# A change to a kernel

A Trainium2 kernel in raw Bass. Each change is traced through the code before it is run; then its result is given, and at the end why.

## The inputs

From the reference program:

~~~python
D_MODEL = 1024
BATCH = 1
SEQ = 1024
DEPTH = 1
N_META = 16
SSD_HEAD_DIM = 64
SSD_INNER = D_MODEL
SSD_HEADS = SSD_INNER // SSD_HEAD_DIM
SSD_GROUPS = 2
SSD_STATE = 128
SSD_CONV = 4
CHUNK = 128
SB_HEAD_DIM = 64
SB_WIDTH = D_MODEL
SB_HEADS = SB_WIDTH // SB_HEAD_DIM
Q_BLOCK = 128
MIX_WIDTH = SSD_INNER + SB_WIDTH
D_FF = 256 * ((8 * D_MODEL // 3 + 255) // 256)
FFN_CONV = 3
EPS = 1e-6
XBC_WIDTH = SSD_INNER + 2 * SSD_GROUPS * SSD_STATE
OFF_Z = 0
OFF_XBC = OFF_Z + SSD_INNER
OFF_DT = OFF_XBC + XBC_WIDTH
OFF_Q = OFF_DT + SSD_HEADS
OFF_K = OFF_Q + SB_WIDTH
OFF_V = OFF_K + SB_WIDTH
IN_COLS = OFF_V + SB_WIDTH
D_MIX = D_MODEL
NORM_EPS = 1e-6
GLA_HEADS = 4
GLA_DK = 64
GLA_DV = 128
GLA_KW = GLA_HEADS * GLA_DK
GLA_VW = GLA_HEADS * GLA_DV
GLA_GATE_RANK = 16
GLA_TAU = 16.0
GLA_CHUNK = 64
RWKV_HEAD = 64
RWKV_W = D_MIX - GLA_VW
RWKV_HEADS = RWKV_W // RWKV_HEAD
RWKV_DECAY_RANK = 64
RWKV_A_RANK = 64
RWKV_GN_EPS = 64e-5
GLA_IN = sum(GLA_SPLITS)
def setup_inputs(seed=0):
    out = dict(first_inputs(seed))
    for name, value in second_inputs(seed + 1).items():
        if name != "x":
            out[name + "_2"] = value
    return out
def setup_inputs(seed=0):
    import zlib
    import numpy as np
    out = dict(_drawn_inputs(seed))
    spreads = {}
    factors = {'ssd_conv_b': 5.757,
     'ffn_conv_b': 8.0,
     'gla_gate_bias_2': 5.15,
     'gla_norm_w_2': 4.399,
     'rwkv_w_up_2': 5.16,
     'rwkv_a0_2': 6.796,
     'rwkv_k_k_2': 15.944,
     'rwkv_k_a_2': 3.761,
     'rwkv_ln_w_2': 4.801,
     'rwkv_ln_b_2': 22.3}
    for name, (base, spread) in spreads.items():
        noise = np.random.default_rng([zlib.crc32(name.encode()), seed]).standard_normal(out[name].shape)
        drawn = base * np.exp(spread * noise) if base else spread * noise
        out[name] = __import__('jax').numpy.asarray(drawn.astype(out[name].dtype))
    for name, factor in factors.items():
        out[name] = (out[name] * factor).astype(out[name].dtype)
    return out
~~~

## The kernel

This version passes the check below. Parts that the changes do not touch are left out, as marked.

~~~python
from contextlib import ExitStack
import math
import concourse.bass as bass
from concourse import mybir
F32 = mybir.dt.float32
F16 = mybir.dt.float16
BF16 = mybir.dt.bfloat16
U32 = mybir.dt.uint32
ALU = mybir.AluOpType
ACT = mybir.ActivationFunctionType
P = 128
D = 1024
DB = D // P
SEQ, META = 1024, 16
T = META + SEQ
BANK = 512
# ... lines 17 to 29 left out
WSCALE = 64.0
SLOTS = 2
F0 = META - 2
FT = (T - F0) // NT
# ... lines 34 to 47 left out
class Phase(ExitStack):
# ... lines 49 to 53 left out
    def semaphore(self, name):
# ... lines 55 to 78 left out
def col(S, name, i=0, n=1):
    at, _ = _COLS[name]
    return S.cols[:, at + i:at + i + n]
def dcol(S, name, b, per=1, j=0):
# ... lines 83 to 86 left out
def linear_buffers(nc, ctx, w, first, kb, tag, side="left", parts=1, raw=None, like=None):
    L = Names()
    L.parts = parts
    L.w, L.first, L.kb, L.fetched, L.slots_cut = w, first, kb, False, 0
    if like is not None and raw is None:
        raw = like.raw
    L.raw = raw if raw is not None else ctx.enter_context(nc.sbuf_tensor(f"wraw_{tag}", [P, SLOTS, kb * P], F32, side=side))
    L.hi = like.hi if like is not None else ctx.enter_context(nc.sbuf_tensor(f"whi_{tag}", [P, SLOTS, kb * P], F16, side=side))
    L.lo = like.lo if like is not None else ctx.enter_context(nc.sbuf_tensor(f"wlo_{tag}", [P, SLOTS, kb * P], F16, side=side))
    L.landed = [ctx.semaphore(f"w_landed{s}_{tag}") for s in range(SLOTS)]
    L.cut = ctx.semaphore(f"w_cut_{tag}")
    L.step = ctx.semaphore(f"w_cut_step_{tag}")
    L.products = ctx.semaphore(f"products_{tag}")
    L.emptied = ctx.semaphore(f"psum_emptied_{tag}")
# ... lines 101 to 104 left out
    L.fetched = True
def stream_weights(sp, L, nb, then=None):
# ... lines 107 to 118 left out
def cut_first(nc, S, pool, L, slots=SLOTS):
    for s in range(L.slots_cut, slots):
        step = Chain(pool, L.step, 2 * s)
# ... lines 122 to 125 left out
    L.slots_cut = slots
# ... lines 127 to 129 left out
        step = Chain(pool, L.step, i * (2 * SLOTS) + 2 * s, alone=S)
# ... lines 131 to 140 left out
def products(nc, pe, L, xs, banks, first, nb, nt=NT, tb=TB, t0=0, after=None, ready=None, between=None):
# ... lines 142 to 186 left out
def fm(ap, nt=NT):
    return ap.rearrange("p (n t) -> p n t", n=nt)
def norm_cut(nc, ctx, tag, src, g, kb, width, hi, lo, side="right"):
    N = Names()
    N.src, N.g, N.kb, N.width, N.hi, N.lo = src, g, kb, width, hi, lo
    N.rs = ctx.enter_context(nc.sbuf_tensor(f"rs_{tag}", [P, width], F32, side=side))
    N.ysd, N.used, N.cut, N.cut_v = (ctx.semaphore(f"{n}_{tag}") for n in ("ys", "y_high", "y_cut", "y_cut_v"))
# ... lines 194 to 203 left out
        dve.wait_ge(N.cut_v, sum(by_vector(a) for a in range(b + 1)))
    elif b >= 0:
        dve.wait_ge(N.cut, sum(not by_vector(a) for a in range(b + 1)))
# ... lines 207 to 229 left out
def start_phase(nc, S, A, L, N, ahead):
    h = S.z[:, :, 0:TW]
    with Phase(nc) as ctx:
        raw = ctx.enter_context(nc.sbuf_tensor("xbc_raw", [P, SLOTS, CONV - 1 + TW], F32))
        acc = ctx.enter_context(nc.sbuf_tensor("xbc_acc", [P, SLOTS, TW], F32))
        sem = lambda n: ctx.semaphore(n)
# ... lines 236 to 244 left out
        (loaded, filled, preset, padded, zeroed, copied, conv, conv_step, silu, squared, added, summed, log, root, evicted) = (sem(n) for n in (
            "params_loaded", "masks_filled", "ones_set", "x_padded", "conv_zeroed", "raw_copied", "conv_done", "conv_step", "silu_done",
            "h_squared", "h_added", "h_summed", "h_log", "h_root", "first_evicted"))
        landed = [sem(f"h_landed{k}") for k in range(DB)]
# ... lines 249 to 478 left out
def ssd_phase(nc, S, L, Lq):
    QUADS, QH = 4, 4
    with Phase(nc) as ctx:
        sb = lambda n, shape: ctx.enter_context(nc.sbuf_tensor(n, shape, F32))
        sem = lambda n: ctx.semaphore(n)
# ... lines 484 to 507 left out
        with nc.Block() as block:
# ... lines 509 to 680 left out
            def _(act):
                def place(g):
                    b, n = g // NT, g % NT
                    act.wait_ge(s_lin, g + 1)
                    nc.scalar.activation(S.z[:, b, n * TB:(n + 1) * TB], lin_ps(g), ACT.Copy, scale=1.0 / WSCALE).then_inc(s_out, 1)
# ... lines 686 to 770 left out
            def _(dve):
# ... lines 772 to 835 left out
                for c in range(NCH):
# ... lines 837 to 847 left out
                    now = gated_by(c - 1)
# ... lines 849 to 878 left out
        self.keys = META + P * self.j
# ... lines 880 to 896 left out
def attention_phase(nc, S, L, Lo, N, qs, ks, v, zacc):
    with Phase(nc) as ctx:
        sem = lambda n: ctx.semaphore(f"att_{n}")
        sb = lambda n, shape, dt=F32: ctx.enter_context(nc.sbuf_tensor(f"att_{n}", shape, dt))
# ... lines 901 to 909 left out
        (s_lin, s_out, s_z, s_keep, s_one, s_scan, s_steps, s_turn, s_copied, s_pv, s_o, s_more, s_stashed) = (sem(n) for n in (
            "lin", "out", "z", "keep", "one", "scan", "v_steps", "turn", "copied", "pv", "o", "more", "stashed"))
# ... lines 912 to 923 left out
        flat = S.ps[:, :, :].rearrange("p a n -> p (a n)")
# ... lines 925 to 945 left out
        with nc.Block() as block:
# ... lines 947 to 1030 left out
            def _(pe):
# ... lines 1032 to 1049 left out
                def scores(n):
# ... lines 1051 to 1055 left out
                    keys = [[x[half(a), t.k0:T] for x in k16[t.p % 2]] for a in range(2)]
# ... lines 1057 to 1113 left out
            def _(act):
                def place(g):
                    b, n = g // NT, g % NT
                    p, kind = b // 3, b % 3
                    w = min(TB, T - n * TB)
                    act.wait_ge(s_lin, g + 1)
                    if kind == 0:
                        if p >= 2:
                            act.wait_ge(s_z, NSTEP * (p - 1))
                        out = (q16[p % 2][0] if p < PAIRS else qs[0])[:, n * TB:n * TB + w]
                    else:
                        if kind == 2 and p >= 1:
                            act.wait_ge(s_steps, p)
                        x = v if kind == 2 else k16[p % 2][0] if p < PAIRS else ks[0]
                        if p == PAIRS:
                            out = x[:, n * TB:n * TB + w]
                    if kind and p < PAIRS:
                        out = backward(x, n)
                    nc.scalar.activation(out, lin_ps(g)[:, 0:w], ACT.Copy, scale=1.0 / WSCALE).then_inc(s_out, 1)
# ... lines 1133 to 1234 left out
            def _(dve):
# ... lines 1236 to 1283 left out
                def scan(n, a):
# ... lines 1285 to 1327 left out
def linear_phase(nc, S, L, xs, nb, out, nt=NT, tb=TB, t0=0, plus=None, after=None, silu=None, norm=None, norm_from=0):
    banks = lambda s: S.ps[:, nt * s:nt * s + nt, :]
# ... lines 1330 to 1415 left out
def link(ctx, tag, w, src, add, hi, lo, post_g, pre_g, buf, r=0):
    C = Names()
    C.w, C.src, C.add, C.hi, C.lo, C.post_g, C.pre_g, C.r = w, src, add, hi, lo, post_g, pre_g, r
    C.buf = buf
    (C.summed, C.ln, C.root, C.made, C.added, C.sq, C.acc, C.x, C.high, C.low) = (
        ctx.semaphore(f"{n}_{tag}") for n in ("summed", "ln", "root", "made", "added", "sq", "acc", "x", "high", "low"))
    return C
def link_root(nc, S, act, C, i, kb):
    act.wait_ge(C.summed, 2 * C.r + i + 1)
    rs = C.buf.rs[i]
    nc.scalar.activation(rs, C.buf.sums(i), ACT.Ln, scale=1.0 / (kb * P), bias=S.eps[:, 0:1]).then_inc(C.ln, 1)
    act.wait_ge(C.ln, 2 * C.r + i + 1)
    nc.scalar.activation(rs, rs, ACT.Exp, scale=-0.5).then_inc(C.root, 1)
# ... lines 1429 to 1458 left out
def link_sum(nc, S, pe, C, i, of=None):
# ... lines 1460 to 1462 left out
def out_phase(nc, S, A, L, Lu, N, y1, early, hs, acc):
    x = S.xhi, S.xlo
    with Phase(nc) as ctx:
        sem = lambda n: ctx.semaphore("o_" + n)
        sb = lambda n, shape: ctx.enter_context(nc.sbuf_tensor("out_" + n, shape, F32))
        ys = sb("y", [P, 4, FW])
        sq, sq2, t, rs, acc2 = sb("sq", [P, NT, FT]), sb("sq2", [P, 2, FT]), sb("t", [P, 4, FT]), sb("rs", [P, 2, FT]), sb("acc2", [P, FT])
        N.y = [ys[:, j, :] for j in range(4)]
        sqz = hs[:, 0:NT, :].rearrange("p a n -> p (a n)")
        s_zsq, s_zacc, s_zsum, s_zln, s_zroot, s_whi, s_cut, s_pr, s_sq, s_acc, s_h = (sem(n) for n in (
# ... lines 1473 to 1487 left out
        buf.rs, buf.sq, buf.acc, buf.t = [rs[:, i, :] for i in range(2)], [sq2[:, i, :] for i in range(2)], acc2[:, :], [t[:, i, :] for i in range(4)]
        buf.sums = lambda i: S.ps[:, 6 + i, 0:FT]
        C = link(ctx, "mix", FT, None, None, None, None, "mix_post_g", "ffn_pre_g", buf)
# ... lines 1491 to 1654 left out
                    nc.vector.scalar_tensor_tensor(part_of("lo", i), raw_of(i), WSCALE, part_of("hi", i), ALU.mult, ALU.subtract).then_inc(s_cut, 1)
# ... lines 1656 to 1719 left out
    hi, lo = (x[:, s, j * P:(j + 1) * P] for x in (L.hi, L.lo))
    xhi, xlo = (x[:, j, F0 + n * FT:F0 + (n + 1) * FT] for x in (S.xhi, S.xlo))
    out = psum_tn(S, s)[:, n, 0:FT]
    nc.tensor.matmul(out, hi, xhi, start=(j == 0), stop=False)
    nc.tensor.matmul(out, hi, xlo, start=False, stop=False)
    return nc.tensor.matmul(out, lo, xhi, start=False, stop=(j == DB - 1))
PLAIN = 4
WINO = FFB - PLAIN
SPLITS = ("A11", "A12", "A22", "S1", "S2", "S3", "S4")
# ... lines 1729 to 1740 left out
def ffn_up_phase(nc, S, L, Ld, hs, ssq, rows, parked_z):
    last, last_x = slice(2 * FT, FW), slice(F0 + 2 * FT, T)
    with Phase(nc) as ctx:
        sb = lambda n, shape=(P, FW), dt=F32: ctx.enter_context(nc.sbuf_tensor(n, list(shape), dt))
        sem = lambda n: ctx.semaphore("ffn_" + n)
        raw, acc = sb("gate_raw"), sb("gate_conv")
# ... lines 1747 to 1754 left out
        s16 = [sb(f"s_{n}", (P, 4, BANK), F16) for n in ("hi", "lo")]
# ... lines 1756 to 1765 left out
        buf.rs, buf.sq, buf.acc = [third(raw, 0), third(raw, 1)], [third(acc, 0), third(acc, 1)], third(raw, 2)
# ... lines 1767 to 1769 left out
        C = link(ctx, "mix_last", FT, lambda k: S.z[:, k, last_x], lambda k: hs[:, k, :], lambda k: S.xhi[:, k, last_x], lambda k: S.xlo[:, k, last_x],
                 "mix_post_g", "ffn_pre_g", buf)
        s_zero, s_raw, s_step, s_conv, s_gelu, s_f, s_fhi, s_flo = (sem(n) for n in ("zero", "raw", "step", "conv", "gelu", "f", "hi", "lo"))
# ... lines 1773 to 1775 left out
        s_hi, s_lo = ({n: sem(f"{n}_{part}") for n in SPLITS} for part in ("hi", "lo"))
# ... lines 1777 to 1790 left out
        with nc.Block() as block:
# ... lines 1792 to 1828 left out
            def _(pool):
                def low_part(b):
                    s = b % SLOTS
                    pool.wait_ge(s_whigh, b - SLOTS + 1)
                    nc.gpsimd.tensor_tensor(L.lo[:, s, :], L.raw[:, s, :], L.hi[:, s, :], ALU.subtract).then_inc(L.cut, 1)
# ... lines 1834 to 2083 left out
            def _(dve):
# ... lines 2085 to 2090 left out
                def t_differences(r):
                    e, j = divmod(r, DB // 2)
                    now = temps_of(r)
# ... lines 2094 to 2204 left out
    buf.rs, buf.acc = [rows[0]] * 2, rows[1]
    buf.sq, buf.t = [rows[2], rows[3]], [rows[4], rows[5], rows[2], rows[3]]
# ... lines 2207 to 2213 left out
def ffn_down_phase(nc, S, A, Lz, Ld, L, down, ssq, parked_h, s_parked_h, parked_z):
    with Phase(nc) as ctx:
        sem = lambda n: ctx.semaphore("d_" + n)
        raw, whi, wlo = (ctx.enter_context(nc.sbuf_tensor(n + "_down", [P, SLOTS, SEQ], dt)) for n, dt in (("raw", F32), ("whi", F16), ("wlo", F16)))
        sq = ctx.enter_context(nc.sbuf_tensor("down_sq", [P, 2, BANK], F32))
        rows = [x[:, :, :].rearrange("p a n -> p (a n)").bitcast(F32) for x in (S.f_hi[1], S.f_lo[1])]
        row = lambda i: rows[i // 3][:, (i % 3) * BANK:(i % 3 + 1) * BANK]
        s_whi, s_cut, s_pr, s_sq, s_acc, s_zb = (sem(n) for n in ("whi", "cut", "products", "sq", "acc", "z_back"))
# ... lines 2222 to 2383 left out
        S.f_hi, S.f_lo = ((kept[i], rest[i], other[i]) for i in range(2))
# ... lines 2385 to 2389 left out
        S.xhi, S.xlo = x
# ... lines 2391 to 2394 left out
SUB = 64
NSUB = SEQ // SUB
NUNIT = SEQ // P
GLA_HEADS = 4
GLA_TAU = 16.0
GLA_DK_SCALE = 64 ** -0.5
GLR, GQ, GK, GV, GG, GLA_B = 0, 1, 3, 5, 9, 13
RWKV_P = 4
RWKV_H = 2 * RWKV_P
MIXED = 12
# ... lines 2405 to 2407 left out
R0, GLA0 = 1, 1 + 3 * RWKV_P
G0 = GLA0 + GLA_B
SECOND_B = G0 + RWKV_P
UNIT0 = GLA0 + GV + GLA_HEADS
# ... lines 2412 to 2414 left out
def second_masks(nc, S, pool, s_set):
    step = Chain(pool, s_set)
# ... lines 2417 to 2421 left out
        last = nc.gpsimd.memset(S.same[half, half], 1.0)
    step(last)
    nc.gpsimd.tensor_tensor(S.incl2[:, :], S.same[:, :], S.upper[:, :], ALU.mult)
    nc.gpsimd.tensor_tensor(S.eye2[:, :], S.ident[:, 0:HD], S.ident[:, HD:P], ALU.add)
    step(nc.gpsimd.memset(S.scan[:, :], 1.0))
    nc.gpsimd.memset(S.scan[:, :].rearrange("p (c t) -> p c t", t=SUB)[:, :, 0:1], 0.0)
def second_in_phase(nc, S, A, L, W, D, plast, ssq, parked_h, s_parked_h, s_set, first_unit, s_first):
    with Phase(nc) as ctx:
        sem = lambda n: ctx.semaphore("si_" + n)
# ... lines 2431 to 2436 stand in the diff
        wa, d = W[:, 6, :], W[:, 7, :]
        kk, a_ = (lambda b: W[:, 8 + b % 2, :]), (lambda b: W[:, 10 + b % 2, :])
        sg, ep, en, em, t, rkr, sq, cum = (W[:, 12 + i, :] for i in range(8))
# ... lines 2440 to 2442 left out
        y = four(flat[:, SUB * SUB:2 * SUB * SUB])
# ... lines 2444 to 2452 left out
        gsq_flat = ssq[:, 0:GLA_HEADS * P]
        gsq = gsq_flat.rearrange("p (h n) -> p h n", n=P)
# ... lines 2455 to 2463 stand in the diff
        s_tp, s_tok, s_gs, s_gam, s_ds, s_st, s_o, s_oc, s_gsq, s_ss, s_ssc = (sem("g" + n) for n in (
            "tp", "tok", "scores", "am", "ds", "st", "o", "oc", "sq", "ss", "ssc"))
        banks = lambda i: S.ps[:, 2 * (i % 2):2 * (i % 2) + 2, :]
# ... lines 2467 to 2478 left out
        units_of = lambda j: (j - UNIT0, j - UNIT0 - 1, j - UNIT0 - 2)
        there = lambda c: 0 <= c < NUNIT
        def place(i):
            if i == 0:
                return wa
            if i < GLA0:
                return ub((i - R0) // 3, (i - R0) % 3)
            if i < G0:
                return W[:, i - GLA0, :]
            return hb(i - G0)
        K_, R_, V_ = range(3)
        with nc.Block() as block:
            @block.sync
            def _(sp):
# ... lines 2493 to 2511 left out
                for i in range(SLOTS, SECOND_B):
                    if i == 2 * SLOTS:
                        sp.wait_ge(C.added, DB)
# ... lines 2515 to 2522 left out
                    if i == 18:
                        sp.wait_ge(s_asb, RWKV_P * 4 * 16)
                        sp.wait_ge(s_parked[RWKV_P - 1], PARKS * 16)
                        sp.dma_start(flat[:, 0:SUB * SUB], D.a.rearrange("c r h n -> (c r h) n")).then_inc(s_at, 16)
                    if i == G0 + 1:
                        sp.wait_ge(s_inv, 1)
                        sp.dma_start(D.y.rearrange("c r h n -> (c r h) n"), flat[:, SUB * SUB:2 * SUB * SUB]).then_inc(s_y, 16)
# ... lines 2530 to 2533 left out
                sp.wait_ge(s_lin, SECOND_B)
                sp.dma_start(first_unit, D.units[0]).then_inc(s_first, 16)
# ... lines 2536 to 2551 stand in the diff
                    if b >= 1:
                        pool.wait_ge(s_parked[b - 1], PARKS * 16)
                    nc.gpsimd.tensor_tensor(kap, kk(b), em, ALU.mult).then_inc(s_pool, 1)
                    if b + 1 < RWKV_P:
                        nc.gpsimd.tensor_tensor(kk(b), kk(b), a_(b), ALU.mult).then_inc(s_pool, 1)
                        pool.wait_ge(s_pool, 2 * b + 2)
                        nc.gpsimd.tensor_tensor(bt, kk(b), en, ALU.mult).then_inc(s_fin, 1)
                    else:
                        pool.wait_ge(s_kn, b + 2)
# ... lines 2561 to 2575 stand in the diff
                    hi, lo = (x[:, i % SLOTS, j * P:(j + 1) * P] for x in (L.hi, L.lo))
                    xhi, xlo = (x[:, j, cols] for x in (S.xhi, S.xlo))
                    out = banks(i)[:, cols.start // BANK, cols.start % BANK:(cols.stop - 1) % BANK + 1]
# ... lines 2579 to 2581 left out
                def narrow(i):
                    pe.wait_ge(L.cut, i + 1)
                    pe.wait_ge(s_out, i - SLOTS + 1)
                    groups = P // GROUP
                    for n in range(2):
                        for j0 in range(0, DB, groups):
                            for w, x in ((L.hi, S.xhi), (L.hi, S.xlo), (L.lo, S.xhi)):
                                for a in range(groups):
                                    j = j0 + a
                                    last = nc.tensor.matmul(banks(i)[a * GROUP:(a + 1) * GROUP, n, :], w[:, i % SLOTS, j * P:j * P + GROUP],
                                                            x[:, j, n * BANK:(n + 1) * BANK], start=(j0 == 0 and w is L.hi and x is S.xhi),
# ... lines 2593 to 2598 stand in the diff
                    pe.wait_ge(L.cut, i + 1)
                    pe.wait_ge(s_out, i - SLOTS + 1)
# ... lines 2601 to 2605 left out
                    last.then_inc(s_lin, 1)
                def first_linears():
# ... lines 2608 to 2610 left out
                    for at, end in ((0, BANK), (BANK, SEQ - LAST), (SEQ - LAST, SEQ)):
                        for i in range(SLOTS):
# ... lines 2613 to 2616 left out
                            if end == SEQ:
                                last.then_inc(s_lin, 1)
                            if i == 0 and end == SEQ - LAST:
                                link_sum(nc, S, pe, C, 1)
                def low_ranks(b):
                    if b == 0:
                        pe.wait_ge(s_up, 16)
                        pe.wait_ge(s_tanh, 1)
# ... lines 2625 to 2627 left out
                    for n in range(2):
                        cols = slice(n * BANK, (n + 1) * BANK)
                        nc.tensor.matmul(xw[:, n, :], up[0:HD, b * P:(b + 1) * P], wa[0:HD, cols], start=True, stop=True)
                        last = nc.tensor.matmul(xa[:, n, :], up[HD:P, b * P:(b + 1) * P], wa[HD:P, cols], start=True, stop=True)
                    last.then_inc(s_x, 1)
                def by_head(out, x, done_):
                    for n in range(2):
                        last = nc.tensor.matmul(out[:, n, :], S.same[:, :], x[:, n * BANK:(n + 1) * BANK], start=True, stop=True)
                    last.then_inc(done_, 1)
                def removal(b):
                    pe.wait_ge(s_fin, b + 1)
                    pe.wait_ge(s_pool, 2 * b + 1)
                    if b + 1 < RWKV_P:
                        pe.wait_ge(s_a, b + 2)
# ... lines 2642 to 2649 left out
                    last.then_inc(s_ab, 1)
                def unit_turns(c):
                    pe.wait_ge(s_gv, 9)
                    pe.wait_ge(s_out, GLA0 + GV + GLA_HEADS)
# ... lines 2654 to 2692 left out
                def amid(j):
                    c, before, _ = units_of(j)
# ... lines 2695 to 2702 left out
                def behind(j):
                    c, before, _ = units_of(j)
# ... lines 2705 to 2709 left out
                for i in range(SECOND_B + 1):
# ... lines 2711 to 2722 left out
                    elif kind == 1:
                        if b < RWKV_P:
                            pe.wait_ge(s_sq, b + 1)
                            pe.wait_ge(s_sg, b + 1)
                            by_head(sums, sq, s_sum)
                        if b >= 1:
                            removal(b - 1)
                    else:
# ... lines 2731 to 2733 left out
                        by_head(bsum, rkr, s_bon)
                    if i == GLA0 + 2:
                        pe.wait_ge(s_out, GLA0 + GLR + 1)
# ... lines 2737 to 2742 left out
                        last.then_inc(s_g, 1)
                    behind(i)
            @block.scalar
# ... lines 2746 to 2755 stand in the diff
                    if i == 0:
                        pass
                    elif i < GLA0:
                        b = (i - R0) // 3
                        if b >= 2:
                            act.wait_ge(s_parked[b - 2], PARKS * 16)
                    elif i == GLA0:
                        act.wait_ge(s_parked[2], PARKS * 16)
                    elif i == GLA0 + GK:
                        act.wait_ge(s_parked[3], PARKS * 16)
                        act.wait_ge(s_am, RWKV_P)
                    elif i >= GLA0 + GG:
# ... lines 2768 to 2774 stand in the diff
                        act.wait_ge(s_parked_h, 3 * 16)
                    act.wait_ge(s_x, b + 1)
                    if b >= 1:
                        act.wait_ge(s_em, b)
                    nc.scalar.activation(fm(sg, 2), xw, ACT.Sigmoid, bias=col(S, "rwkv_w0_2", b)).then_inc(s_sg, 1)
                    if b >= 2:
                        act.wait_ge(s_fin, b - 1)
                    nc.scalar.activation(fm(a_(b), 2), xa, ACT.Sigmoid, bias=col(S, "rwkv_a0_2", b)).then_inc(s_a, 1)
                    act.wait_ge(s_kk, b + 1)
                    if b >= 1:
                        act.wait_ge(s_kn, b)
                    nc.scalar.activation(sq, kk(b), ACT.Square).then_inc(s_sq, 1)
                def decays(b):
# ... lines 2788 to 2792 left out
                    nc.scalar.activation(ep, cum, ACT.Exp, scale=-DECAY).then_inc(s_ex, 1)
                    nc.scalar.activation(en, cum, ACT.Exp, scale=DECAY).then_inc(s_ex, 1)
                    act.wait_ge(s_em, b + 1)
                    nc.scalar.activation(em, em, ACT.Exp, scale=-DECAY).then_inc(s_ex, 1)
                    act.wait_ge(s_max, b + 1)
                    nc.scalar.activation(sq, sq, ACT.Ln).then_inc(s_ln, 1)
                    act.wait_ge(s_ln, b + 1)
# ... lines 2800 to 2816 left out
                for j in range(SECOND_B + 2):
# ... lines 2818 to 2824 left out
                    if 1 <= j <= SECOND_B:
                        empty(j - 1)
                    if j == 1:
                        act.wait_ge(s_mixed, 1)
                        nc.scalar.activation(wa[0:HD, :], wa[0:HD, :], ACT.Tanh).then_inc(s_tanh, 1)
# ... lines 2830 to 2834 left out
                    if j == GLA0 + 4:
                        act.wait_ge(s_gv, 2)
                        nc.scalar.activation(low, low, ACT.Exp).then_inc(s_exps, 1)
                        act.wait_ge(s_exps, 1)
                        nc.scalar.activation(low, low, ACT.Ln, bias=1.0).then_inc(s_ga, 1)
                    if j == GLA0 + 5:
# ... lines 2841 to 2843 left out
                    if j == GLA0 + 6:
                        act.wait_ge(s_gv, 7)
                        nc.scalar.activation(low, low, ACT.Exp).then_inc(s_ga, 1)
                    if there(c):
                        unit_sums_out(c)
# ... lines 2849 to 2864 stand in the diff
                    if b >= 1:
                        dve.wait_ge(s_asb, 64 * b)
                    nc.vector.tensor_tensor(asb, S.ps[:, 6:8, :].rearrange("p a (c n) -> p a c n", n=SUB),
                                            S.excl[:, :].unsqueeze(1).unsqueeze(1).to_broadcast([P, 2, NUNIT, SUB]), ALU.mult).then_inc(s_am, 1)
                def key_steps(b):
# ... lines 2870 to 2873 left out
                    nc.vector.tensor_scalar(kk(b), ub(b, K_), col(S, "rwkv_k_k_2", b), None, ALU.mult).then_inc(s_kk, 1)
                    dve.wait_ge(s_sg, b + 1)
                    if b >= 1:
                        dve.wait_ge(s_ex, 3 * b)
                        dve.wait_ge(s_fin, b)
                    nc.vector.tensor_tensor_scan(cum, S.scan[:, :], sg, 0.0, ALU.mult, ALU.add).then_inc(s_cum, 1)
                    dve.wait_ge(s_cum, b + 1)
                    nc.vector.tensor_tensor(em, cum, sg, ALU.subtract).then_inc(s_em, 1)
                def receptance_steps(b):
                    dve.wait_ge(s_sum, b + 1)
                    nc.vector.tensor_scalar(fm(sq, 2), sums, 1e-24, None, ALU.max).then_inc(s_max, 1)
                    if b >= 1:
                        removal_out(b - 1)
                    dve.wait_ge(s_a, b + 1)
                    step(nc.vector.tensor_scalar(t, a_(b), -1.0, col(S, "rwkv_k_a_2", b), ALU.add, ALU.mult))
                    step(nc.vector.scalar_tensor_tensor(t, t, 1.0, ub(b, K_), ALU.add, ALU.mult))
                    if b >= 1:
                        dve.wait_ge(s_bon, b)
                    nc.vector.scalar_tensor_tensor(rkr, ub(b, R_), col(S, "rwkv_r_k_2", b), t, ALU.mult, ALU.mult).then_inc(s_rkr, 1)
                def value_steps(b):
                    dve.wait_ge(s_ex, 3 * b + 3)
# ... lines 2895 to 2898 left out
                    dve.wait_ge(s_rs, b + 1)
                    nc.vector.tensor_tensor(kk(b), kk(b), sq, ALU.mult).then_inc(s_kn, 1)
                    dve.wait_ge(s_bon, b + 1)
                    if b >= 1:
                        dve.wait_ge(s_parked[b - 1], PARKS * 16)
                    nc.vector.tensor_tensor(fm(bonus, 2), bsum, fm(ub(b, V_), 2), ALU.mult).then_inc(s_bn, 1)
                    if b + 1 == RWKV_P:
# ... lines 2906 to 2911 stand in the diff
                        if j == 2 + 3 * b:
                            key_steps(b)
# ... lines 2914 to 2919 left out
                def diag(base, j0, j1, i0, i1):
                    both = flat[:, base:base + 2 * STEP].rearrange("p (s r) -> p s r", s=2)[:, :, 0:HALF * SUB]
                    return both.rearrange("p s (j i) -> p s j i", i=SUB)[:, :, j0:j1, i0:i1]
                solve = Chain(dve, s_solve, 1)
                def substitute(n0, n1):
                    if n0 == 1:
                        dve.wait_ge(s_at, 16)
                        dve.wait_ge(s_solve, 1)
                        solve(nc.vector.tensor_scalar(diag(Y, 0, HALF, 0, HALF), diag(AT, 0, HALF, 0, HALF), -1.0, None, ALU.mult))
                        solve(nc.vector.memset(flat[:, SUB * SUB:2 * SUB * SUB][:, 0::SUB + 1], 1.0))
                    for n in range(n0, n1):
                        w = HALF - 1 - n
                        part = tmp[:, 0:2 * n * w].rearrange("p (s j i) -> p s j i", s=2, j=n)
                        solve(nc.vector.tensor_tensor(part, diag(Y, 0, n, n, n + 1).to_broadcast([P, 2, n, w]),
                                                      diag(AT, n, n + 1, n + 1, HALF).to_broadcast([P, 2, n, w]), ALU.mult))
                        rest = diag(Y, 0, n, n + 1, HALF)
                        ins = nc.vector.tensor_tensor(rest, rest, part, ALU.subtract)
                        if n < HALF - 2:
                            solve(ins)
                    if n1 == HALF - 1:
                        ins.then_inc(s_inv, 1)
# ... lines 2941 to 2958 stand in the diff
                gate(nc.vector.tensor_copy(dec[:, :, :], low[:, :, SUB - 1::SUB]))
                for c in range(2):
                    bc = gb[:, c, :].rearrange("p (n t) -> p n t", t=SUB)
# ... lines 2962 to 2968 stand in the diff
                gate(nc.vector.tensor_tensor(k, k, gx, ALU.mult))
# ... lines 2970 to 2980 left out
                def unit_state(c):
                    dve.wait_ge(s_ds, c + 1)
                    for n in range(2):
# ... lines 2984 to 2987 left out
                                                                  ds_ps[n][:, j * P:(j + 1) * P], ALU.mult, ALU.add)
# ... lines 2989 to 2994 stand in the diff
                    if there(c - 1):
                        unit_squares(c - 1)
                    if c in rest:
# ... lines 2998 to 3003 stand in the diff
        sb = lambda n, shape: ctx.enter_context(nc.sbuf_tensor("ru_" + n, shape, F32))
        sem = lambda n: ctx.semaphore("ru_" + n)
        part = lambda ap, at, n: ap[:, at:at + n]
        low_w, mid_w, high_w = (W[:, i:j, :].rearrange("p a n -> p (a n)") for i, j in ((0, 5), (13, 15), (19, 21)))
        flat = S.h_flat
        gate = flat[:, 0:RWKV_P * SEQ].rearrange("p (q n) -> p q n", q=RWKV_P)
# ... lines 3010 to 3012 left out
        x11 = S.scan[:, :].rearrange("p (s h n) -> p s h n", s=2, h=H)
        tkv = mid_w.rearrange("p (s j q a n) -> p s j q a n", s=2, j=2, q=RWKV_P, a=2)
        rb = part(flat, 4 * SEQ, 2 * SEQ).rearrange("p (s h n) -> p s h n", s=2, h=H)
        rk = part(flat, 6 * SEQ, SEQ).rearrange("p (h n) -> p h n", h=H)
        nw = part(flat, 7 * SEQ, SEQ).rearrange("p (h a n) -> p h a n", h=H, a=2)
# ... lines 3018 to 3025 left out
        sq, rs = (sb(n, [P, RWKV_P, P]) for n in ("y_sq", "y_rs"))
        o, og, ors = W[:, GV:GV + GLA_HEADS, :], W[:, GG:GG + GLA_HEADS, :], W[:, 15:19, :]
        mhi, mlo = merged
        s_center, s_sq, s_var, s_ln, s_rs, s_v, s_hi, s_lo, s_gl, s_grs, s_gv, s_ghi, s_glo, s_back, s_res = (sem("f" + n) for n in (
# ... lines 3030 to 3065 left out
        with nc.Block() as block:
# ... lines 3067 to 3134 left out
            def _(pe):
# ... lines 3136 to 3259 left out
                for c in range(-1, NUNIT):
                    now, ahead = c >= 0, c + 1 < NUNIT
# ... lines 3262 to 3314 left out
            def _(dve):
# ... lines 3316 to 3335 left out
                def keys(c):
                    dve.wait_ge(s_zt, c + 1)
                    dve.wait_ge(s_w, c)
                    nc.vector.tensor_copy(z[:, :, 0, :].rearrange("p (a q) n -> p a q n", a=2), by_half(bank(0))).then_inc(s_z0, 1)
                    dve.wait_ge(s_bt, c + 1)
                    nc.vector.tensor_copy(tokb[:, :, :, :].rearrange("p q a n -> p (q a n)"), bank(1)).then_inc(s_tokb, 1)
# ... lines 3342 to 3375 left out
                for c in range(-1, NUNIT):
                    now, ahead = c >= 0, c + 1 < NUNIT
# ... lines 3378 to 3426 left out
            def _(act):
# ... lines 3428 to 3442 left out
                for c in range(-1, NUNIT):
                    now, ahead = c >= 0, c + 1 < NUNIT
# ... lines 3445 to 3511 left out
def second_layer(nc, S, A, ctx, L, ssq, down, parked_h, s_parked_h, out):
# ... lines 3513 to 3517 left out
    sb = lambda e, n, shape, dt=F32, **kw: e.enter_context(nc.sbuf_tensor(n, shape, dt, **kw))
    W = Rows(sb(ctx, "second_work", [P, W_HIGH, SEQ]), down)
    S.same, S.incl2 = (sb(ctx, n, [P, P]) for n in ("same_chunk", "incl2"))
    S.incl, S.excl, S.eye2 = (sb(ctx, n, [P, SUB]) for n in ("incl", "excl", "eye2"))
    S.scan = sb(ctx, "scan_starts", [P, SEQ])
    plast = sb(ctx, "rwkv_last", [P, RWKV_P, NSUB])
    s_set, s_result = (ctx.semaphore(n) for n in ("masks_set", "result_out"))
# ... lines 3525 to 3532 left out
def persistent(nc, ctx, S):
    sb = lambda n, shape, dt=F32: ctx.enter_context(nc.sbuf_tensor(n, shape, dt))
    S.cols = sb("params", [P, NCOL])
    S.ones = sb("ones", [P, P])
    S.ident = sb("ident", [P, P])
    S.upper = sb("upper", [P, P])
    S.strict = sb("strict", [P, P])
    S.unseen = sb("unseen", [P, P])
    S.eps = sb("eps", [P, 1])
    S.gn_eps = sb("gn_eps", [P, 1])
    S.waited = ctx.enter_context(nc.semaphore("waited"))
    S.ps = ctx.enter_context(nc.psum_tensor("ps", [P, 8, BANK], F32))
def program(nc, A, out):
    with ExitStack() as ctx:
        S = Names()
        Phase.cleared.clear()
        persistent(nc, ctx, S)
        S.z = ctx.enter_context(nc.sbuf_tensor("z", [P, DB, TP], F32))
        x_scope = ExitStack()
        S.free_x = x_scope.close
        S.xhi, S.xlo = (x_scope.enter_context(nc.sbuf_tensor(n, [P, DB, TW], F16)) for n in ("x_hi", "x_lo"))
# ... lines 3554 to 3584 left out
        S.h = S.z[:, :, 0:TW]
        S.h_flat = S.z[:, :, :].rearrange("p a n -> p (a n)")
# ... lines 3587 to 3650 left out
~~~

## The check

Each version is built for the chip and then run in the instruction-level simulator with its race detector on. The run must end, and the outputs must be finite and agree with the reference within bounds. A version can fail by a data race, a semaphore race, a deadlock, NaN or inf, wrong values, a read of memory that it has not written, or a refusal by the build. The simulator fills memory that was never written with NaN and refuses most reads of bytes that still belong to an earlier tile.

## Change 1, to the kernel above

~~~diff
--- before.py
+++ after.py
@@ -2431,6 +2431,8 @@
         up = ctx.enter_context(nc.sbuf_tensor("decay_up", [P, RWKV_P * P], F32))
         gate_up = ctx.enter_context(nc.sbuf_tensor("gate_up", [P, 2 * P], F32))
         dec = ctx.enter_context(nc.sbuf_tensor("gla_dec", [P, 2, NSUB], F32))
+        mu_prev, mu_now = (ctx.enter_context(nc.sbuf_tensor(n, [P, GLA0], F32)) for n in ("mu_before", "mu_own"))
+        mu_at = lambda i: MIXED if i == 0 else (4, 0, 8)[(i - R0) % 3] + (i - R0) // 3
         flat = S.h_flat
         hb = lambda i: flat[:, i * SEQ:(i + 1) * SEQ]
         ub = lambda b, kind: W[:, 3 * (b % 2) + kind, :]
@@ -2455,9 +2457,9 @@
         buf = link_buffers(S, [W[:, 8 + i // 2, (i % 2) * BANK:(i % 2) * BANK + LAST] for i in range(6)], LAST)
         C = ffn_link(ctx, S, "ffn_last", W.high, "C", buf)
         gsum = W[:, 15:19, :]
-        (s_up, s_lin, s_out, s_w64, s_hi, s_x, s_sum, s_ab, s_bon, s_g, s_tanh, s_sg, s_a, s_sq, s_ex, s_ln, s_rs, s_exps, s_step, s_mixed, s_kk,
+        (s_up, s_lin, s_out, s_hi, s_x, s_sum, s_ab, s_bon, s_g, s_tanh, s_sg, s_a, s_sq, s_ex, s_ln, s_rs, s_exps, s_step, s_mixed, s_kk,
          s_cum, s_em, s_max, s_am, s_rkr, s_rv, s_kn, s_bn, s_fin, s_pool, s_asb, s_at, s_solve, s_inv, s_cols, s_y, s_gv, s_ga) = (sem(n) for n in (
-            "up", "lin", "out", "w64", "hi", "x", "sum", "ab", "bon", "g", "tanh", "sg", "a", "sq", "ex", "ln", "rs", "exps", "step", "mixed", "kk",
+            "up", "lin", "out", "hi", "x", "sum", "ab", "bon", "g", "tanh", "sg", "a", "sq", "ex", "ln", "rs", "exps", "step", "mixed", "kk",
             "cum", "em", "max", "am", "rkr", "rv", "kn", "bn", "fin", "pool", "asb", "at", "solve", "inv", "cols", "y", "gv", "ga"))
         s_clear, s_gate = sem("clear"), sem("gate_up")
         s_parked = [sem(f"parked{b}") for b in range(RWKV_P)]
@@ -2536,16 +2538,6 @@
                 sp.wait_ge(s_y, 32)
             @block.gpsimd
             def _(pool):
-                def scaled(i):
-                    if i < SECOND_B:
-                        pool.wait_ge(L.landed[i % SLOTS], 16 * (i // SLOTS + 1))
-                        raw = L.raw[:, i % SLOTS, :]
-                        nc.gpsimd.tensor_scalar(raw, raw, WSCALE, 1.0, ALU.mult, ALU.mult).then_inc(s_w64, 1)
-                def low_part(i):
-                    if i < SECOND_B:
-                        pool.wait_ge(s_hi, i - 1)
-                        w = i % SLOTS
-                        nc.gpsimd.tensor_tensor(L.lo[:, w, :], L.raw[:, w, :], L.hi[:, w, :], ALU.subtract).then_inc(L.cut, 1)
                 def keys(b):
                     pool.wait_ge(s_kn, b + 1)
                     pool.wait_ge(s_ex, 3 * b + 3)
@@ -2561,15 +2553,10 @@
                         nc.gpsimd.tensor_tensor(bt, bt, en, ALU.mult).then_inc(s_fin, 1)
                 nc.gpsimd.memset(gate_up[:, :], 0.0).then_inc(s_clear, 1)
                 second_masks(nc, S, pool, s_set)
-                for j in range(SECOND_B):
-                    if j:
-                        low_part(j + 1)
-                    scaled(j + 2)
-                    for b in range(RWKV_P):
-                        if j == 4 + 3 * b:
-                            keys(b)
-                    if j == 2:
-                        nc.gpsimd.memset(flat[:, SUB * SUB:2 * SUB * SUB], 0.0).then_inc(s_solve, 1)
+                pool.wait_ge(C.added, DB)
+                nc.gpsimd.memset(flat[:, SUB * SUB:2 * SUB * SUB], 0.0).then_inc(s_solve, 1)
+                for b in range(RWKV_P):
+                    keys(b)
             @block.tensor
             def _(pe):
                 def product(i, cols, j):
@@ -2593,6 +2580,7 @@
                                                             stop=(j0 > 0 and w is L.lo), skip_group_check=True)
                     last.then_inc(s_lin, 1)
                 def linear(i, between):
+                    pe.wait_ge(s_mixed, min(i - SLOTS + 1, GLA0))
                     if i == GLA0:
                         narrow(i)
                         return
@@ -2746,10 +2734,10 @@
             def _(act):
                 def high(i):
                     if i < SECOND_B:
-                        act.wait_ge(s_w64, i - 1)
+                        act.wait_ge(L.landed[i % SLOTS], 16 * (i // SLOTS + 1))
                         if i >= SLOTS:
                             act.wait_ge(s_lin, i - SLOTS + 1)
-                        nc.scalar.activation(L.hi[:, i % SLOTS, :], L.raw[:, i % SLOTS, :], ACT.Copy).then_inc(s_hi, 1)
+                        nc.scalar.activation(L.hi[:, i % SLOTS, :], L.raw[:, i % SLOTS, :], ACT.Copy, scale=WSCALE).then_inc(s_hi, 1)
                 def empty(i):
                     act.wait_ge(s_lin, i + 1)
                     func = ACT.Copy
@@ -2768,7 +2756,10 @@
                         func = ACT.Silu
                         if i >= G0:
                             act.wait_ge(s_inv, 1)
-                    nc.scalar.activation(fm(place(i), 2), banks(i), func, scale=1.0 / WSCALE).then_inc(s_out, 1)
+                    if i < GLA0:
+                        nc.scalar.activation(fm(place(i), 2), banks(i), ACT.Identity, scale=mu_now[:, mu_at(i):mu_at(i) + 1]).then_inc(s_out, 1)
+                    else:
+                        nc.scalar.activation(fm(place(i), 2), banks(i), func, scale=1.0 / WSCALE).then_inc(s_out, 1)
                 def gates(b):
                     nc.scalar.preload_act_table(ACT.Sigmoid)
                     if b == 0:
@@ -2849,16 +2840,21 @@
             @block.vector
             def _(dve):
                 step = Chain(dve, s_step)
+                nc.vector.tensor_scalar(mu_prev[:, :], col(S, "rwkv_mu_2", 0, GLA0), 1.0 / WSCALE, None, ALU.mult)
+                nc.vector.tensor_scalar(mu_now[:, :], col(S, "rwkv_mu_2", 0, GLA0), -1.0 / WSCALE, 1.0 / WSCALE, ALU.mult, ALU.add)
                 for n in range(DB + 2):
                     link_post(nc, S, dve, C, n)
                 for n in range(DB + 1):
                     link_pre(nc, S, dve, C, n)
+                def low_part(i):
+                    dve.wait_ge(s_hi, i - SLOTS + 1)
+                    w = i % SLOTS
+                    nc.vector.scalar_tensor_tensor(L.lo[:, w, :], L.raw[:, w, :], WSCALE, L.hi[:, w, :], ALU.mult, ALU.subtract).then_inc(L.cut, 1)
                 def mix(i):
-                    ub_, mu = place(i), col(S, "rwkv_mu_2", MIXED if i == 0 else (4, 0, 8)[(i - R0) % 3] + (i - R0) // 3)
+                    now = place(i)[:, 1:SEQ]
+                    before = banks(i).rearrange("p a n -> p (a n)")[:, 0:SEQ - 1]
                     dve.wait_ge(s_out, i + 1)
-                    nc.vector.tensor_scalar(d[:, 0:1], ub_[:, 0:1], -1.0, None, ALU.mult)
-                    step(nc.vector.tensor_tensor(d[:, 1:SEQ], ub_[:, 0:SEQ - 1], ub_[:, 1:SEQ], ALU.subtract))
-                    nc.vector.scalar_tensor_tensor(ub_, d, mu, ub_, ALU.mult, ALU.add).then_inc(s_mixed, 1)
+                    nc.vector.scalar_tensor_tensor(now, before, mu_prev[:, mu_at(i):mu_at(i) + 1], now, ALU.mult, ALU.add).then_inc(s_mixed, 1)
                     dve.wait_ge(s_mixed, i + 1)
                 def removal_out(b):
                     dve.wait_ge(s_ab, b + 1)
@@ -2906,6 +2902,7 @@
                         dve.wait_ge(s_kn, b + 1)
                         nc.vector.tensor_tensor(bt, kk(b), a_(b), ALU.mult).then_inc(s_kn, 1)
                 for j in range(1, GLA0 + 3):
+                    low_part(j + 1)
                     if j - 1 < GLA0:
                         mix(j - 1)
                     for b in range(RWKV_P):
@@ -2941,18 +2938,22 @@
                         dve.wait_ge(s_inv, 1)
                         nc.vector.tensor_copy(x11, y[:, 0:HALF, 0:HALF].rearrange("p m k -> p k m")).then_inc(s_cols, 1)
                 gate = Chain(dve, s_gv)
+                low_part(GLA0 + 4)
                 dve.wait_ge(s_g, 1)
                 for c in range(2):
                     last = nc.vector.tensor_scalar(fm(gx[:, c, :], 2), gate_ps(c), col(S, "gla_gate_bias_2", c), None, ALU.add)
                 gate(last)
                 gate(nc.vector.scalar_tensor_tensor(low, gx, -1.0, gx, ALU.mult, ALU.min))
+                low_part(GLA0 + 5)
                 dve.wait_ge(s_ga, 1)
                 gate(nc.vector.scalar_tensor_tensor(gx, gx, 0.0, low, ALU.min, ALU.subtract))
                 gate(nc.vector.tensor_scalar(gx, gx, 1.0 / GLA_TAU, None, ALU.mult))
                 for c in range(2):
                     last = nc.vector.tensor_tensor_scan(gb[:, c, :], S.scan[:, :], gx[:, c, :], 0.0, ALU.mult, ALU.add)
                 gate(last)
+                low_part(GLA0 + 6)
                 substitute(1, 6)
+                low_part(GLA0 + 7)
                 dve.wait_ge(s_ga, 3)
                 dve.wait_ge(s_out, GLA0 + GV)
                 nc.vector.scalar_tensor_tensor(q, q, GLA_DK_SCALE, low, ALU.mult, ALU.mult)
@@ -2962,7 +2963,10 @@
                     last = nc.vector.tensor_tensor(low[:, c, :].rearrange("p (n t) -> p n t", t=SUB),
                                                    bc[:, :, SUB - 1:SUB].to_broadcast([P, NSUB, SUB]), bc, ALU.subtract)
                 gate(last)
-                substitute(6, 15)
+                substitute(6, 10)
+                low_part(GLA0 + 8)
+                substitute(10, 15)
+                low_part(GLA0 + 9)
                 dve.wait_ge(s_ga, 4)
                 nc.vector.memset(gst, 0.0)
                 gate(nc.vector.tensor_tensor(kst, k, low, ALU.mult))
@@ -2989,6 +2993,7 @@
                         last.then_inc(s_st, 1)
                 rest = {0: (19, 22), 1: (22, 26), 2: (26, HALF - 1)}
                 substitute(15, 19)
+                low_part(UNIT0 + 1)
                 for c in range(NUNIT + 1):
                     if there(c):
                         unit_front(c)
@@ -2998,6 +3003,8 @@
                         substitute(*rest[c])
                     if there(c):
                         unit_state(c)
+                    if UNIT0 + 2 + c < SECOND_B:
+                        low_part(UNIT0 + 2 + c)
 def rwkv_units_phase(nc, S, D, W, plast, L, spare, ssq, merged, parked_h, back, out, s_result, first_unit, s_first):
     H = RWKV_H
     with Phase(nc) as ctx:
~~~

### Trace

Step 1. Hunks in order. The constants are R0=1, GLA0=13, G0=26, UNIT0=22, SECOND_B=30, SLOTS=2.
- 2431: adds `mu_prev`, `mu_now` ([P,13] F32, 52 bytes each) and `mu_at`.
- 2455: drops semaphore `s_w64` from both the targets and the names.
- 2536: removes Pool's `scaled` and `low_part`.
- 2561: Pool now waits `C.added` for DB, memsets `flat[:, 4096:8192]`, then runs `keys(0..3)` in a row.
- 2593: `linear` waits `s_mixed` for `min(i-1, 13)`.
- 2746: `high` waits `L.landed` and scales by WSCALE.
- 2768: for i < 13, `empty` uses Identity with `mu_now` as a per-partition scale.
- 2849: DVE forms the two mu tables and gains `low_part`; `mix` reads PSUM `banks(i)`.
- 2906, 2941, 2962, 2989, 2998: place the `low_part` calls on DVE.

Step 2. Names and indices. `mu_at(0)`=12, and the others are 4+b, 0+b, 8+b with b≤3, so 0..12. The tables hold columns 0..12. Both target and string lists drop exactly one entry at the same position (`w64` after `out`), so later names keep their pairing. The two buffers add 104 bytes before padding; a total cannot be formed from the printed lines.

Step 3. Arithmetic of the mix. The old result is u[t] + mu(u[t-1]-u[t]), and column 0 gets u[0](1-mu). Now ACT writes psum[t]·(1-mu)/64 to all 1024 columns. DVE adds psum[t-1]·mu/64 to columns 1..1023, reading `[:, 0:SEQ-1]` of the two flattened banks. `mu_now` = mu·(-1/64)+1/64, which is the right factor. Column 0 needs nothing more. The values agree up to rounding.

Step 4. Operand legality. The new `scalar_tensor_tensor` has one PSUM tensor, one SBUF tensor and a [P,1] SBUF scalar. The Trainium skill's PSUM page allows at most one PSUM tensor input on VectorE and says pointer scalars do not count. The read spans two adjacent banks, 1023 fp32 contiguous. ACT takes a per-partition scale pointer. The output overlaps its SBUF input at identical addresses only. Nothing here is refused.

Step 5. Are the mu tables complete when ACT and DVE read them? The two `tensor_scalar` carry no increment. ACT reads `mu_now` in `empty(0)` after `act.wait_ge(s_lin, 1)`. The first linears need the last columns of xhi/xlo, which the link forms, and `link_post`/`link_pre` follow the table writes on DVE. VectorE is strict FIFO, so a later completed DVE increment covers them. The bodies of the link helpers are left out, but s_lin 1 cannot come before the link has run. DVE's own read waits `s_out` 1, downstream of the same point. The order rests on that dependence.

Step 6. Does PE overwrite a bank while DVE reads it? `mix(i)` reads banks 0-1 for even i, 2-3 for odd, after `s_out` i+1. The next writer is linear(i+2), which now waits `s_mixed` i+1. Trips: linear(2) waits 1, linear(7) waits 6, narrow(13) waits 12 (mix(11), same banks), linear(14) waits 13 (mix(12)), linear(29) stays at 13. The wait stands ahead of the `narrow` branch. ACT and DVE do not collide on a bank either, since `mix(i)` follows ACT's evacuation of it and ACT's next is the other pair.

Step 7. Coverage of `low_part`. Loop j=1..15 gives blocks 2..16; then 17, 18, 19, 20, 21, 22; then `UNIT0 + 1`=23; c=0..5 gives 24..29, and c=6 gives 30, which the guard refuses. Every block 2..29 appears once, in order. `L.cut` for block i reaches i+1, as `pe.wait_ge(L.cut, i + 1)` expects.

Step 8. Races on raw/hi/lo. `low_part(i)` waits `s_hi` i-1, which is `high(i)`; that waited `s_lin` i-1, so product i-2 has left the slot. For i=2 the values are 1 and 1. The next `high(i+2)` waits `s_lin` i+1, which needed `L.cut` i+1, so L.hi is not rewritten under DVE's read. `high(2)` waits landed[0] 32, `high(29)` landed[1] 240, matching i//2+1 loads. SP's wait for a free raw slot is left out, but `L.cut` still ends the reading of raw because it follows `s_hi`. lo = 64·raw − hi with hi = fp16(64·raw), as before. `L.cut` passes from whoever cut blocks 0 and 1 to DVE (their two counts come from PE's `sem_inc`): block 2's increment follows s_lin 1, after block 0's cut was used.

Step 9. Does Pool's memset come too early? Formerly it followed `scaled(4)`, which waited for block 4; SP waited `C.added` DB before the code for i=4. Now the same semaphore is waited directly, but completion of `link_pre` is no longer implied. Could `link_pre` or the parking of h still read `flat` after the adds? The body and operands of `ffn_link` are left out. `ffn_link` takes `W.high`, and `gates(0)` waits `s_parked_h` 48 before the row 12 write and the chain to the down rows, which points to the summed h lying there. The old memset had no wait on that parking either. The printed lines show no reader left behind, though the operands are unseen.

Step 10. Pool's `keys(b)` without the old pacing. Removed with it: landed and s_hi waits. Its overwrites of kap and bt must follow PE's removal(b-1). `keys(b)` waits `s_kn` b+1, incremented in `value_steps(b)`, after `receptance_steps(b)` ran `removal_out(b-1)` with `dve.wait_ge(s_ab, b)`. `s_parked[b-1]` and `s_ex` 3b+3 remain. `s_solve` still gets its first increment from the memset, before DVE's chain.

Step 11. Deadlock in the first loop? DVE trip j now needs high(j+1), which needs linear(j-1). PE's linear(i) needs low_part(i) at DVE j=i-1 and mix(i-2) at the same trip, so DVE work at trip j may rely on PE through trip j+1. key_steps(b) at j=2+3b needs low_ranks(b); removal_out(3) belongs near j=15 and PE trip 15. PE's exact trips are left out (2711-2722), but one trip of slack exists. SP's loads: DVE at j needs block j+1; the old keys(b) at j=4+3b already needed block 6+3b via `scaled(j + 2)`, so parks could not precede that load, and DVE now needs only 5+3b there.

Step 12. Deadlock later? low_part(17) needs linear(15), free once cut 16 came at j=14. ACT at j=17 waits `s_gv` 2, incremented before low_part(18). SP at i=27 waits `s_inv`, reached in c=2 after blocks up to 25. For units, linear(22+c) needs low_part(22+c), done at c-2, and linear(23+c) one trip earlier than its unit state. `units_of` puts `before` at j-23, consistent with `s_ds` by trip 23+c. No cycle appears.

Step 13. Weighing. No certain fault is found. The riskiest new access is DVE's read of `banks(i)` in `mix`, closed by `pe.wait_ge(s_mixed, min(i - SLOTS + 1, GLA0))`. What remains is the unseen operand set behind the earlier memset and the unseen trip order on PE and SP. The forecast is a pass.

Verdict before the run: it passes the check (chance of passing: 82 in 100).

### Result

The version failed with a data race.

~~~text
RaceCondition: Single-core race (core 0)
READ(scan_starts) without proper synchronization with prior op WRITE(scan_starts) which is Pool instruction #299, but this READ is only synchronized with Pool instructions through #289.
Prior Instruction I-21809 :  PL Memset out=[dt.float32@scan_starts_set:[[1024, 128], [1, 1024]]] mode=Const constant=1065353216  update:S[masks_set]++1
Current Instruction I-24445 : DVE TensorScalarPtr wait:S[si_sg]>=1 out=[dt.float32@ffn_out_set+6144:[[8192, 128], [1, 1024]]] in=[dt.float32@scan_starts_set:[[1024, 128], [1, 1024]], 0, dt.float32@second_work_set+12288:[[13312, 128], [1, 1024]]] op0=AluOpType.mult reverse0=False op1=AluOpType.add reverse1=False apply_transpose=False is_tensor_scalar_addr=False is_scalar_tensor_tensor=True is_tensor_tensor_scan=True negate_second_output=False  update:S[si_cum]++1
~~~

## Trying a fix

The message sets Pool #299, the memset of `S.scan` to 1.0 in `second_masks`, against the DVE `tensor_tensor_scan` of `key_steps`. That scan waits `s_sg` 1, but knows Pool only through #289. `s_set` is incremented by the memset, yet no printed DVE line waits for it, and the memset that zeroes the chunk starts carries no increment. Formerly Pool's `low_part` followed `second_masks` and its `L.cut` reached DVE through PE, `s_lin`, ACT and `s_out`. Moving `low_part` to DVE cut that path. A repair needs a wait on a Pool increment behind all the masks: `s_solve` 1 from the next memset. It belongs before the product that raises `s_kk`: PE's `by_head` reads `S.same` after `s_sq`, downstream of `s_kk`, and lost the same order, as did `removal_out`, which reads `S.excl`.

~~~diff
--- before.py
+++ after.py
@@ -2868,4 +2868,6 @@
                     if b >= 2:
                         dve.wait_ge(s_fin, b - 1)
+                    if b == 0:
+                        dve.wait_ge(s_solve, 1)
                     nc.vector.tensor_scalar(kk(b), ub(b, K_), col(S, "rwkv_k_k_2", b), None, ALU.mult).then_inc(s_kk, 1)
                     dve.wait_ge(s_sg, b + 1)
~~~

The `s_solve` memset follows both writes of `S.scan` in Pool order, so DVE's wait covers them, and `s_kk` carries that order to ACT and PE. The later `s_solve` increments are DVE's own, after the wait. Pool needs only `C.added` DB, likely reached in the link before this loop, so no cycle is expected. The remaining risk is another order that ran through Pool's removed work, behind left-out lines; a pass is likelier. Chance of passing: 82 in 100.

The patched version passed the check.

The run confirms the cause: one wait ends the race and no second fault shows; the patched version was not run on a chip. The patch cures the fault, covering the masks through Pool's program order. `key_steps(0)` now also awaits the `flat` memset. `removal_out` did not lose its order after Pool: it waits `s_ab`, which PE raises in `removal` after waiting for `s_fin` and `s_pool`, and Pool raises those in `keys`, after `second_masks`. Nor did the path by `L.cut` and `s_out` reach the first scan: `key_steps(0)` follows `mix(1)`, which waits `s_out` 2, while Pool's first `low_part` cut block 2, whose evacuation brings `s_out` to 3. The old order must have reached DVE by another path, such as from `s_w64` on ACT or, through `s_sg`, from `L.cut` on PE; the trip orders that decide it are left out. The cover of PE's `S.same` was not tested alone.

## Why change 1 failed

The deciding rule is in the Trainium skill's architecture page: engines run in parallel, and unsynchronised access to the same memory is a real hazard. Before the change, Pool's increments of `s_w64` and `L.cut`, issued after the masks, protected the readers without naming them. A chip has no ordering here either. Whether a chip would read stale bytes was not tried.

The trace in hindsight. Step 10, "Removed with it: landed and s_hi waits", listed the waits that Pool lost but not the increments that other engines lost. Step 8 noticed that "`L.cut` passes from whoever cut blocks 0 and 1 to DVE" and checked only raw, hi and lo.

No step asked what orders the writes of `second_masks` before the readers of `S.scan` and `S.same`; step 11 named `key_steps` only for deadlock. The printed code shows the last memset without an increment, no printed wait on `s_set` in DVE's `key_steps` or PE's `by_head`, and no Pool increment after the masks that is awaited ahead of the first scan. Following Pool's next increments to their waits would have shown it.

Step 13 named the `banks(i)` read as the riskiest access; that edge was sound, and the patched version keeps it. Its list of what remains left out the masks, so its forecast of a pass was wrong.

To carry over. When a change moves a producer's work off an engine, list the semaphore increments that leave with it. For everything that engine wrote earlier without a direct wait (masks, constants), find which remaining increment still reaches each reader before its first read.
